# A change to a kernel

A Trainium2 kernel in raw Bass. Each change is traced through the code before it is run; then its result is given, and at the end why.

## The inputs

From the reference program:

~~~python
D_MODEL = 1024
BATCH = 1
SEQ = 256
DEPTH = 1
ATTN_HEAD_DIM = 64
ATTN_HEADS = D_MODEL // ATTN_HEAD_DIM
ATTN_KV_HEADS = ATTN_HEADS // 4
ATTN_GROUP = ATTN_HEADS // ATTN_KV_HEADS
WINDOW = 128
MLSTM_HEADS = 8
MLSTM_V_DIM = D_MODEL // MLSTM_HEADS
MLSTM_QK_DIM = MLSTM_V_DIM // 2
MLSTM_CHUNK = 64
CONV_WIDTH = 4
GATE_SOFTCAP = 15.0
D_FF = ((8 * D_MODEL // 3 + 127) // 128) * 128
FFN_RESIDUAL_WEIGHT = 0.5
NORM_EPS = 1e-6
SZ_AQ = ATTN_HEADS * ATTN_HEAD_DIM
SZ_AK = ATTN_KV_HEADS * ATTN_HEAD_DIM
SZ_AV = ATTN_KV_HEADS * ATTN_HEAD_DIM
SZ_MQ = MLSTM_HEADS * MLSTM_QK_DIM
SZ_MK = MLSTM_HEADS * MLSTM_QK_DIM
SZ_MV = MLSTM_HEADS * MLSTM_V_DIM
SZ_MO = MLSTM_HEADS * MLSTM_V_DIM
SZ_MI = MLSTM_HEADS
SZ_MF = MLSTM_HEADS
SZ_GATES = 2 * D_MODEL
F_OFFSET = SPLIT_POINTS[7]
IN_WIDTH = SPLIT_POINTS[8] + SZ_GATES
MEM_TOKENS = 256
EPS = 1e-6
GLA_HEADS = 4
GLA_DK = 64
GLA_DV = 128
GLA_GATE_RANK = 16
GLA_GATE_NORM = 16.0
GLA_CHUNK = 64
MLA_HEADS = 8
MLA_V = 64
def setup_inputs(seed=0):
    out = dict(first_inputs(seed))
    for name, value in second_inputs(seed + 1).items():
        if name != "x":
            out[name + "_2"] = value
    return out
def setup_inputs(seed=0):
    import zlib
    import numpy as np
    out = dict(_drawn_inputs(seed))
    spreads = {}
    factors = {'attn_sinks': 7.427,
     'mlstm_head_norm': 2.941,
     'norm_mix_2': 3.087,
     'gla_gate_b_2': 2.87,
     'gla_out_norm_2': 7.546,
     'mla_q_a_norm_2': 8.0,
     'mla_kv_a_norm_2': 8.0,
     'mla_q_norm_2': 8.0,
     'mla_k_norm_2': 8.0,
     'norm_xa_2': 8.0,
     'norm_mem_2': 8.0,
     'xa_q_norm_2': 8.0,
     'xa_k_norm_2': 8.0,
     'norm_ffn_2': 13.47,
     'ffn_conv_b_2': 18.749}
    for name, (base, spread) in spreads.items():
        noise = np.random.default_rng([zlib.crc32(name.encode()), seed]).standard_normal(out[name].shape)
        drawn = base * np.exp(spread * noise) if base else spread * noise
        out[name] = __import__('jax').numpy.asarray(drawn.astype(out[name].dtype))
    for name, factor in factors.items():
        out[name] = (out[name] * factor).astype(out[name].dtype)
    return out
~~~

## The kernel

This version passes the check below. Parts that the changes do not touch are left out, as marked.

~~~python
import numpy as np
import concourse.bass as bass
from concourse import mybir
from contextlib import ExitStack
P = 128
T = 256
TB = T // P
D = 1024
DC = D // P
FF = 2816
FC = FF // P
FP = FC // 2
SLAB = 11 * 256
VEC_LOADS, SMALL_LOADS = 27, 12
EPS = 1e-6
NEG = -1.0e30
C_ID, C_ONE = 0, 128
C_PREV, C_OWN, C_ZERO, C_OWN2 = 256, 384, 512, 768
C_RESET, C_GLA, C_HOT = 896, 1152, 1280
C_INV, C_EPS = 1344, 1360
C_ALL = 1361
V_FFN1, V_MIX, V_FFN2, V_FINAL, V_MIX2, V_XA, V_MEM, V_FFN3 = 0, 8, 16, 24, 32, 40, 48, 56
V_BQ, V_BK, V_BMQK, V_BMO, V_BG = 64, 72, 74, 82, 90
V_HEAD, V_GATEB, V_GLA, V_QA, V_KVA, V_XQ, V_XK, V_MLAQ, V_MLAK = 106, 114, 116, 117, 119, 120, 121, 122, 123
VEC0 = 124
V_FCW, V_FCB, V_MCONV = 128, 128 + 3 * FC, 128 + 4 * FC
VEC1 = 4 * FC + 32
V_FIN32 = 248
I_AQ, I_AK, I_AV, I_MQK, I_MV, I_MO, I_MI, I_G = 0, 1024, 1280, 1536, 2560, 3584, 4608, 4624
J_Q, J_K, J_V, J_ALR, J_OG, J_CQ, J_CKV, J_PE = 0, 256, 512, 1024, 1040, 1552, 1808, 1936
STAGES = [("f1u", 22, 22), ("f1d", 8, 4), ("wq", 4, 4), ("wkv", 2, 2), ("wmqk", 4, 4), ("wmv", 4, 4),
# ... lines 32 to 34 left out
def first_numbers():
    slab, acc, s, n = {}, {}, 0, 0
    for name, slabs, accs in STAGES:
        slab[name], acc[name] = s, n
        s, n = s + slabs, n + accs
# ... lines 40 to 46 stand in the diff
    ]
    found = {}
    for kind, signals, each, stages in kinds:
# ... lines 50 to 66 left out
    for sem, order in chains.items():
        base = 0
        for sig, n in order:
            found[sig] = (sem, base)
# ... lines 71 to 90 left out
def build(nc, A, consts, out):
    f32, f32r, i32 = mybir.dt.float32, mybir.dt.float32r, mybir.dt.int32
    ALU, ACT = mybir.AluOpType, mybir.ActivationFunctionType
    MUL, ADD, SUB, MAX, MIN = ALU.mult, ALU.add, ALU.subtract, ALU.max, ALU.min
    SLAB0, ACC0, SLABS = first_numbers()
    ctx = ExitStack()
    with ctx:
        def sb(name, shape, dt=f32, scope=ctx):
            return scope.enter_context(nc.sbuf_tensor(name, shape, dt))
        sems = {}
        def S(name):
            name = SHARED.get(name, (name, 0))[0]
            if name not in sems:
                sems[name] = ctx.enter_context(nc.semaphore("s_" + name))
            return sems[name]
        def signal(name, count):
            return S(name), SHARED.get(name, (name, 0))[1] + count
        raw = sb("raw", [P, 2, SLAB])
        half = sb("half", [P, 16])
        wh = sb("wh", [P, 2, SLAB], f32r)
        wl = sb("wl", [P, 2, SLAB], f32r)
        rest = sb("rest", [P, 16])
        xT = sb("xT", [P, DC, T])
        xn = sb("xn", [P, DC, T])
        sq = sb("sq", [P, 4, 512])
        cst = sb("cst", [P, C_ALL])
        vec = sb("vec", [P, 256])
        std = sb("std", [P, 512])
        rstd = sb("rstd", [P, 512])
        bav = sb("bav", [P, 256])
        with ExitStack() as sc:
            bmv = sb("bmv", [P, 1024], scope=sc)
# ... lines 123 to 127 left out
        nsink = sb("nsink", [P, 32])
        wif = sb("wif", [P, DC, 16])
        wifw = sb("wifw", [P, DC, 40])
        walr = sb("walr", [P, DC, 16])
        w2g = sb("w2g", [16, 256])
        bif = sb("bif", [8, 4])
        stmp = sb("stmp", [P, 2, 512])
        vv = sb("vv", [P, 4])
        root = sb("root", [P, 4])
# ... lines 137 to 140 left out
        gq96 = sb("gq96", [P, 96])
        gk32 = sb("gk32", [P, 32])
        gk1 = sb("gk1", [P, 1])
        posi = sb("posi", [P, TB], i32)
# ... lines 145 to 182 left out
        ah = sb("ah", [P, DC, T], f32r)
        al = sb("al", [P, DC, T], f32r)
        with ExitStack() as sc:
            xraw = sb("xraw", [P, TB, D], scope=sc)
# ... lines 187 to 218 left out
        with ExitStack() as sc:
# ... lines 220 to 223 left out
            with ExitStack() as s2:
                gpad = sb("gpad", [P, 2, T + 2], scope=s2)
                gcv = sb("gcv", [P, 512], scope=s2)
                vraw = sb("vraw", [P, 2, P], scope=s2)
# ... lines 228 to 259 left out
        L = [ctx.enter_context(nc.psum_tensor(f"acc{i}", [P, 512], f32)) for i in range(2)]
        Q = [ctx.enter_context(nc.psum_tensor(f"part{i}", [P, 512], f32)) for i in range(6)]
        ident = cst[:, C_ID:C_ID + P]
        ones = cst[:, C_ONE:C_ONE + P]
        eps = cst[:, C_EPS:C_EPS + 1]
        def col(n, lo=0, hi=P):
            return vec[lo:hi, n:n + 1]
        def pairs(t, j):
            return t[:, 2 * j:2 * j + 2, :].rearrange("p c t -> p (c t)")
        def rpair(t, j):
            return t[:, :, :].rearrange("p c t -> p (c t)")[:, bass.ds(j * 512, 512)]
        def f(ap):
            return ap.bitcast(f32)
# ... lines 273 to 278 stand in the diff
        M_HEADS = ((0, 1, 2), (3, 4, 5), (6, 7))
        M_BANKS = ((Q[2], Q[3]), (Q[4], Q[5]), (Q[0], Q[1]))
        alr = kr[0:16, :]
# ... lines 282 to 292 left out
        def loaded(eng, s, i=0):
            eng.wait_ge(*signal(f"raw{s % 2}", 16 * (s // 2 + 1) + 16 * i))
        def lo_ready(eng, s, i, half):
            eng.wait_ge(*signal("w_lo", 2 * s + half + 1 + 4 * i))
        def slab_used(eng, s, i=0, half=1):
            eng.wait_ge(*signal("w_used", 2 * s + half + 1 + 4 * i))
        def acc_freed(eng, n, i=0):
            eng.wait_ge(*signal(f"acc_free{n % 2}", n // 2 + 1 + i))
# ... lines 301 to 316 left out
        EXTRA = {SLAB0["w2"]: "pe", SLAB0["uq"]: "uq", SLAB0["ukv"]: "ukv"}
# ... lines 318 to 331 left out
        def split_hi(act, s, i=0, only=None):
            if s >= SLABS:
                return
            loaded(act, s, i)
            slot = s % 2
            if s in EXTRA:
                slab_used(act, s - 2)
                todo = parts(EXTRA[s], wh, slot)
                for n, (d, r) in enumerate(todo):
                    ins = nc.scalar.activation(d, r, ACT.Copy)
                ins.then_inc(S("w_hi"), 2)
                return
            nk, nw = shape_of(s)
            for half, (a, b) in enumerate(halves(nk)):
                if only is not None and half != only:
                    continue
                if s >= 2:
                    slab_used(act, s - 2, i, half if shape_of(s - 2) == (nk, nw) and s - 2 not in EXTRA else 1)
                nc.scalar.activation(wh[:, slot, a * nw:b * nw], raw[:, slot, a * nw:b * nw],
                                     ACT.Copy).then_inc(S("w_hi"), 1)
        def split_lo(dve, s, i=0, only=None):
            if s >= SLABS:
                return
            slot = s % 2
            if s in EXTRA:
                dve.wait_ge(*signal("w_hi", 2 * s + 2))
                for (d, r), (h, _) in zip(parts(EXTRA[s], wl, slot), parts(EXTRA[s], wh, slot)):
                    ins = nc.vector.tensor_tensor(d, r, f(h), SUB)
                ins.then_inc(S("w_lo"), 2)
                return
            nk, nw = shape_of(s)
            for half, (a, b) in enumerate(halves(nk)):
                if only is not None and half != only:
                    continue
                dve.wait_ge(*signal("w_hi", 2 * s + half + 1 + 4 * i))
                nc.vector.tensor_tensor(wl[:, slot, a * nw:b * nw], raw[:, slot, a * nw:b * nw],
                                        f(wh[:, slot, a * nw:b * nw]), SUB).then_inc(S("w_lo"), 1)
        block = ctx.enter_context(nc.Block())
# ... lines 370 to 376 stand in the diff
                if s >= 2:
                    sp.wait_ge(*signal("w_lo", 2 * s - 2 + 4 * i))
                nk, nw = shape_of(s)
                if kind == "pe":
                    d = raw[:, s % 2, 0:8 * 160].rearrange("p (k c) -> p k c", k=8)
                elif kind == "uq":
                    d = raw[:, s % 2, 0:1536].rearrange("p (k c) -> p k c", k=2)
                elif kind == "ukv":
                    d = raw[:, s % 2, 0:1024]
                else:
                    d = raw[:, s % 2, 0:nk * nw].rearrange("p (k c) -> p k c", k=nk)
                sp.dma_start(d, src).then_inc(S(f"raw{s % 2}"), 16)
            def many(name, w, first):
                s0, count = SLAB0[name], dict((n, c) for n, c, _ in STAGES)[name]
# ... lines 391 to 398 left out
            def gains_and_biases():
                rows = [(V_MIX, "mix_norm"), (V_FFN2, "ffn2_norm"),
                        (V_MIX2, "norm_mix_2"), (V_XA, "norm_xa_2"), (V_MEM, "norm_mem_2"), (V_FFN3, "norm_ffn_2"),
                        (V_GATEB, "gla_gate_b_2"), (V_GLA, "gla_out_norm_2"), (V_QA, "mla_q_a_norm_2"),
                        (V_KVA, "mla_kv_a_norm_2"), (V_XQ, "xa_q_norm_2"), (V_XK, "xa_k_norm_2")]
                todo = []
                for v, name in rows:
                    n = A[name].shape[1] // P
                    todo.append((vraw[v:v + n, 0, :], A[name][0].rearrange("(c p) -> c p", p=P)))
                todo.append((vraw[V_FINAL:V_FINAL + 8, 0, :], A["final_norm"].rearrange("(c p) -> c p", p=P)))
                todo.append((vraw[V_HEAD:V_HEAD + 8, 0, :], A["mlstm_head_norm"][0]))
                b = A["b_in"][0]
                for v, lo, n in ((V_BQ, I_AQ, 10), (V_BMQK, I_MQK, 8), (V_BMO, I_MO, 8), (V_BG, I_G, 16)):
                    todo.append((vraw[v:v + n, 0, :], b[lo:lo + n * P].rearrange("(c p) -> c p", p=P)))
                for v, name in ((V_MLAQ, "mla_q_norm_2"), (V_MLAK, "mla_k_norm_2")):
                    g = A[name]
                    todo += [(vraw[v:v + 1, 0, 0:96], g), (vraw[v:v + 1, 0, 96:112], g[:, 80:96]),
                             (vraw[v:v + 1, 0, 112:128], g[:, 64:80])]
# ... lines 417 to 435 stand in the diff
                        sp.dma_start(d, w[:, :, bass.ds(i * 256, 256)]).then_inc(S(f"raw{(s0 + r) % 2}"), 16)
                d = down_w.rearrange("(k p) c -> p k c", p=P)
                s0 = SLAB0[down]
                with sp.Fori(0, 4) as i:
                    for r in range(2):
                        load(s0 + r, i, d[:, 11 * r:11 * r + 11, bass.ds(i * 256, 256)])
# ... lines 442 to 445 left out
            for k in range(4):
                if k == 3:
                    sp.wait_ge(*signal("m_M", 1))
                    sp.dma_start(rows[0].rearrange("(h t) -> h t", h=8), Mx[:, :]).then_inc(S("rows_out"), 16)
                load(SLAB0["wmv"] + k, 0, win[:, :, I_MV + k * 256:I_MV + (k + 1) * 256])
            sp.wait_ge(*signal("rows_out", 16))
            sp.dma_start(w0[:, :, :].rearrange("p c t -> p (c t)"), rows.broadcast_to([P, 8 * T])).then_inc(S("rows_in"), 16)
# ... lines 453 to 457 left out
            sp.wait_ge(*signal("m_num", 3))
            sp.dma_start(memraw[:, :, :], A["mem_2"][0].rearrange("(b p) c -> p b c", p=P)).then_inc(S("mem_in"), 16)
            feed_forward("f2u", "f2d", A["ffn2_w_gate"][0], A["ffn2_w_up"][0], A["ffn2_w_down"][0])
            s0 = SLAB0["w2"]
# ... lines 462 to 476 left out
            for tb in range(TB):
                sp.wait_ge(*signal("resa", tb + 1))
                sp.wait_ge(*signal("resd", tb + 1))
# ... lines 480 to 482 left out
        def _(pe):
            mm = nc.tensor.matmul
# ... lines 485 to 499 left out
            def norm_spread(st):
                pe.wait_ge(*signal(st + "_rc", 1))
                last = 4 if st == "n5" else 2
                for n in range(last):
                    ins = mm(Q[0][:, n * P:(n + 1) * P], rcol[:, n:n + 1].broadcast_to([P, P]), ident,
                             start=n == 0, stop=n == last - 1, skip_group_check=True)
                ins.then_inc(S(st + "_sp"), 1)
# ... lines 507 to 511 left out
            def product(s, i, nk, n, xh, xl, k0=0, first=True, last=True, tokens=False,
                        before=None, width=P, part=None, used=(1, 1), nw=256, c0=0):
                o, slot = L[n % 2], s % 2
                for half, (ka, kb) in enumerate(halves(nk)):
# ... lines 516 to 518 left out
                    for k in range(ka, kb):
                        if before is not None:
                            before(k)
                        for m in range(2):
                            rows = P if m == 0 else width
                            dst = o[0:rows, m * T:(m + 1) * T]
# ... lines 525 to 535 left out
                            for q, (a, b) in enumerate(three):
                                ins = mm(dst, a, b, start=st and q == 0, stop=en_ and q == 2, skip_group_check=True)
                    if used[half]:
                        ins.then_inc(S("w_used"), used[half])
            def opening(name, st, xh, xl, extra=None):
# ... lines 541 to 546 stand in the diff
                    product(s + 1, 0, 8, n + 1, xh, xl, before=lambda k: (late(st)(k), extra(k)))
                else:
                    product(s + 1, 0, 8, n + 1, xh, xl, before=late(st))
            def by_pairs(name, st, xh, xl):
                s, n = SLAB0[name], ACC0[name]
# ... lines 552 to 562 stand in the diff
                        product(s + r, i, 8, n + r, ah, al)
                s, n = SLAB0[down], ACC0[down]
                for q in range(4):
                    open_acc(n + q)
                    for r in range(2):
                        if q == 0:
                            pe.wait_ge(*signal(up + "_hl", FP if r else 6))
                        product(s + 2 * q + r, 0, 11, n + q, hh, hl, k0=11 * r, first=r == 0, last=r == 1)
                        if between is not None:
                            between(q, r)
            def attention(st, units, scores, prob, probT, values, outputs):
# ... lines 574 to 591 left out
                def do_outputs(u):
# ... lines 593 to 596 left out
                    for lo, hi, o0, hs in outputs:
                        for b in range(units[u]):
# ... lines 599 to 601 left out
                            ins = mm(bank[lo:hi, o0:o0 + P * len(hs)], v, x, start=b == 0 and o0 == 0,
                                     stop=b == units[u] - 1, skip_group_check=True)
                    ins.then_inc(S(st + "_pv"), 1)
                return do_scores, do_transposes, do_outputs
# ... lines 606 to 629 stand in the diff
                open_acc(n + k)
                product(s + k, 0, 8, n + k, ah, al)
            s, n = SLAB0["wkv"], ACC0["wkv"]
            open_acc(n)
            product(s, 0, 8, n, ah, al)
# ... lines 635 to 735 left out
            def key_sums():
                pe.wait_ge(*signal("la_sq", 1))
                for b in range(TB):
                    mm(Q[1][:, b:b + 1], sq[:, 2, b * P:(b + 1) * P], ones[:, 0:1], start=b == 0, stop=True,
                       skip_group_check=True)
# ... lines 741 to 1022 left out
        def _(act):
            A_ = nc.scalar.activation
            def norm_part(st, g, ready, j, src=xT, xh=ah):
                ready(act, j)
                for c in (2 * j, 2 * j + 1):
                    ins = A_(xh[:, c, :], src[:, c, :], ACT.Copy, scale=col(g + c))
                ins.then_inc(S(st + "_hi"), 1)
                ins = A_(sq[:, j, :], pairs(src, j), ACT.Square, scale=1.0 / 32)
                if st == "n5":
                    for c in (2 * j, 2 * j + 1):
                        ins = A_(xn[:, c, :], src[:, c, :], ACT.Square, scale=col(V_FIN32 + c))
                ins.then_inc(S(st + "_sq"), 1)
            def norm_parts(st, g, ready):
                for j in range(4):
                    norm_part(st, g, ready, j)
# ... lines 1038 to 1043 left out
            def norm_root(st):
                if st == "n5":
                    act.wait_ge(*signal("n5_v", 1))
                    A_(root[:, 0:4], vv[:, 0:4], ACT.Sqrt).then_inc(S(st + "_sd"), 1)
                else:
                    act.wait_ge(*signal(st + "_ss", 1))
                    A_(root[:, 0:2], Q[0][:, T:T + 2], ACT.Sqrt, bias=eps).then_inc(S(st + "_sd"), 1)
            def from_accs(name):
                n = ACC0[name]
                return lambda e, j: acc_freed(e, n + j)
            def stage_loop(name, nslabs, evac, st=None):
                s, n = SLAB0[name], ACC0[name]
                def body(i, last):
                    for r in range(2):
                        if last and r == 1:
                            split_hi(act, s + 2 * i + 2)
                        else:
                            split_hi(act, s + r + 1, i)
                        if st is not None and isinstance(i, int) and i == 0 and r == 1:
                            norm_root(st)
                        if evac is not None:
# ... lines 1065 to 1078 stand in the diff
                        A_(sil[:, :], gcv[:, :], ACT.Silu).then_inc(S(up + "_si"), 1)
                    else:
                        acc_freed(act, n, i)
                        A_(sil[:, :], sil[:, :], ACT.Silu).then_inc(S(up + "_si"), 1)
                    if last:
                        split_hi(act, s + 2 * i + 3)
                    else:
# ... lines 1086 to 1094 stand in the diff
                    if q > 0:
                        split_hi(act, s + 2 * q + 1)
                        if part is not None:
                            part(q - 1)
                    if between is not None:
                        between(q)
                    split_hi(act, s + 2 * q + 2)
                if part is not None:
                    part(3)
            def attention(st, units, prob, probT, sinks=False):
                def exps(u):
                    for h in range(4):
                        act.wait_ge(*signal(st + "_mx", 4 * u + h + 1))
                        w = units[u] * P
                        A_(prob[:, u % 2, h, 0:w], prob[:, u % 2, h, 0:w], ACT.Exp, bias=rmx[:, u % 2, h:h + 1],
                           scale=-1.0, accum_out=rsm[:, u % 2, h:h + 1]).then_inc(S(st + "_ex"), 1)
# ... lines 1111 to 1113 left out
                def transposed(u):
                    act.wait_ge(*signal(st + "_tp", u + 1))
                    if u >= 1:
                        act.wait_ge(*signal(st + "_pv", u))
                    for b in range(units[u]):
# ... lines 1119 to 1156 stand in the diff
                name, v, dst, k = ("wmo", V_BMO, sigo, m - 8) if m < 12 else ("wg", V_BG, gate, m - 12)
                acc_freed(act, ACC0[name] + k)
                for half in range(2):
                    c = 2 * k + half
                    ins = A_(dst[:, c, :], stmp[:, k % 2, half * T:(half + 1) * T], ACT.Sigmoid, bias=col(v + c))
                ins.then_inc(S("sig"), 1)
            def m_weights(g):
# ... lines 1164 to 1167 left out
                A_(v, v, ACT.Exp, scale=-1.0).then_inc(S("m_w"), 1)
# ... lines 1169 to 1176 left out
            for m in range(MIX):
# ... lines 1178 to 1187 left out
                if m == 1:
# ... lines 1189 to 1191 left out
                    A_(ti[:, T:512], ti[:, T:512], ACT.Tanh, bias=bif[:, 3:4], scale=1.0 / 15).then_inc(S("if_use"), 1)
                    act.wait_ge(*signal("if_use", 1))
                    A_(lse[:, :], ti[:, T:512], ACT.Exp, scale=-15.0).then_inc(S("m_e"), 1)
                    act.wait_ge(*signal("m_e", 1))
                    A_(lse[:, :], lse[:, :], ACT.Ln, bias=1.0).then_inc(S("m_e"), 1)
# ... lines 1197 to 1229 left out
            def memory_hi(q):
                if q == 0:
                    act.wait_ge(*signal("mem_in", 16))
                    for b in range(TB):
                        if b:
                            act.wait_ge(*signal("mem_sq", b))
                        A_(stmp[:, :, :].rearrange("p a t -> p (a t)"), memraw[:, b, :], ACT.Square, scale=1.0 / 32,
                           accum_out=ms7[:, b:b + 1]).then_inc(S("mem_sq"), 1)
# ... lines 1238 to 1279 left out
            def values_in(j):
                b, g = j % 2, j // 2
                A_(by_head(vm[:, b, g * 256:(g + 1) * 256], 4), by_head(Q[2 + j][:, :], 4)[:, :, 64:P], ACT.Copy,
                   scale=akv[:, b:b + 1]).then_inc(S("vm"), 1)
# ... lines 1284 to 1422 left out
            def xa_exps(u):
                for h in range(4):
                    act.wait_ge(*signal("xa_mx", 4 * u + h + 1))
                    A_(prob2[:, u, h, :], prob2[:, u, h, :], ACT.Exp, bias=rmx[:, u, h:h + 1],
                       scale=-1.0, accum_out=rsm[:, u, h:h + 1]).then_inc(S("xa_ex"), 1)
# ... lines 1428 to 1462 left out
        def _(dve):
# ... lines 1464 to 1469 left out
            def norm_low(st, g, j, src=xT, xh=ah, xl=al):
                dve.wait_ge(*signal(st + "_hi", j + 1))
                for c in (2 * j, 2 * j + 1):
                    ins = V.scalar_tensor_tensor(xl[:, c, :], src[:, c, :], col(g + c), f(xh[:, c, :]), MUL, SUB)
                ins.then_inc(S(st + "_lo"), 1)
            def norm_lows(st, g):
                for j in range(4):
                    norm_low(st, g, j)
# ... lines 1478 to 1484 left out
            def norm_factor(st):
                dve.wait_ge(*signal(st + "_sd", 1))
                V.reciprocal(rcol[:, 0:2], root[:, 0:2]).then_inc(S(st + "_rc"), 1)
                dve.wait_ge(*signal(st + "_rc", 1))
                dve.wait_ge(*signal(st + "_sp", 1))
                V.tensor_copy(rstd[:, 0:T], Q[0][:, 0:T]).then_inc(S(st + "_rs"), 1)
                dve.wait_ge(*signal(st + "_rs", 1))
# ... lines 1492 to 1496 left out
            def stage_loop(name, nslabs, evac, st=None):
                s, n = SLAB0[name], ACC0[name]
                def body(i, last):
                    for r in range(2):
# ... lines 1501 to 1503 left out
                            split_lo(dve, s + r + 1, i)
                        if st is not None and isinstance(i, int) and i + r == 0:
# ... lines 1506 to 1520 stand in the diff
                                w = vec[:, bass.ds(V_FCW + j * FC + m + i * 2, 1)]
                                o, x = gcv[:, m * T:(m + 1) * T], gpad[:, m, j:j + T]
# ... lines 1523 to 1526 left out
                                else:
                                    dve.wait_ge(*signal(up + "_cv", 6 * i + 2 * j + m - 1))
                                    ins = V.scalar_tensor_tensor(o, x, w, o, MUL, ADD)
                                ins.then_inc(S(up + "_cv"), 1)
# ... lines 1531 to 1535 left out
                    dve.wait_ge(*signal(up + "_sr", i + 1))
                    V.tensor_tensor(hid[:, :], L[(n + 1) % 2][:, :], sil[:, :], MUL).then_inc(free_sem(n + 1), 1)
                    if last:
                        split_lo(dve, s + 2 * i + 3)
                    else:
# ... lines 1541 to 1548 stand in the diff
                for q in range(4):
                    if q > 0:
# ... lines 1551 to 1557 stand in the diff
                    if between is not None:
                        between(q)
                if low is not None:
                    low(3)
# ... lines 1562 to 1567 left out
            def attention(st, units, prob, scale, mask, yout, sink=None):
                def maxima(u):
# ... lines 1570 to 1573 left out
                    for h in range(4):
                        V.tensor_tensor_reduce(out=prob[:, u % 2, h, 0:w], in0=Q[h % 2][:, (h // 2) * 256:(h // 2) * 256 + w],
                                               in1=mask(units[u]), scale=-scale, scalar=sink(u, h) if sink else 3.0e38,
                                               op0=ADD, op1=MIN, accum_out=rmx[:, u % 2, h:h + 1]).then_inc(S(st + "_mx"), 1)
# ... lines 1578 to 1591 left out
                            .then_inc(S(st + "_pn"), 1)
                def leave(u):
                    dve.wait_ge(*signal(st + "_pv", u + 1))
                    yout(u, Q[4 + u % 2]).then_inc(S(st + "_yo"), 1)
# ... lines 1596 to 1613 stand in the diff
                V.memset(wifw[:, :, 8:32], 0.0)
                V.tensor_tensor(wifw[:, :, 0:8], wif[:, :, 0:8], gc, MUL)
                V.tensor_tensor(wifw[:, :, 32:40], wif[:, :, 8:16], gc, MUL).then_inc(S("narrow"), 1)
                V.tensor_copy(gk1[0:64, :], col(V_MLAK, 0, 64))
                V.memset(gk1[64:96, :], 1.0)
                V.tensor_scalar(bif[:, 2:4], bif[:, 0:2], 1.0 / 15, None, MUL).then_inc(S("if_b"), 1)
# ... lines 1620 to 1632 left out
                    link(V.scalar_tensor_tensor(ang[:, :, :], turn[:, :, :], -c, ang[:, :, :], MUL, ADD))
                link(V.tensor_scalar(quarter[:, :, :], ang[:, :, :], float(np.pi / 2), None, ADD))
                link(V.tensor_scalar(tmpr[:, :, :], quarter[:, :, :], float(np.pi), TWO_PI, ALU.is_gt, MUL))
# ... lines 1636 to 1642 stand in the diff
            def with_bias(name, dst, v):
                def evac(i, r):
                    k = 2 * i + r
                    scaled_out(name, k, dst(k))
# ... lines 1647 to 1698 left out
            def conv(c):
                part = std[:, (c % 2) * T:(c % 2 + 1) * T]
# ... lines 1701 to 2100 left out
            def low(j):
# ... lines 2102 to 2151 left out
            for j in range(2):
                dve.wait_ge(*signal("xo_hi", j + 1))
                V.tensor_tensor(pairs(ml, j), Q[2 + j][:, :], f(pairs(mh, j)), SUB).then_inc(S("xo_lo"), 1)
            for k in range(4):
# ... lines 2156 to 2159 left out
                V.tensor_tensor(pairs(xT, k), L[n % 2][:, :], pairs(xT, k), ADD).then_inc(free_sem(n), 1)
# ... lines 2161 to 2169 left out
        def _(pool):
            G = nc.gpsimd
            def norm_pairs(st):
                for j in range(1, 4):
                    pool.wait_ge(*signal(st + "_sq", j + 1))
                    if j > 1:
                        pool.wait_ge(*signal(st + "_ps", j - 1))
                    G.tensor_tensor(sq[:, 0, :], sq[:, 0, :], sq[:, j, :], ADD).then_inc(S(st + "_ps"), 1)
                    if st == "n5":
                        if j > 1:
                            pool.wait_ge(*signal("n5_ps2", j - 1))
                        G.tensor_tensor(pairs(xn, 0), pairs(xn, 0), pairs(xn, j), ADD).then_inc(S("n5_ps2"), 1)
            def feed_forward(up):
# ... lines 2183 to 2189 stand in the diff
            pool.wait_ge(*signal("n2_ss", 1))
            G.memset(mv[:, :, :, P:P + 1], 1.0)
            G.memset(pad[:, :, 0:3], 0.0).then_inc(S("pad0"), 1)
# ... lines 2193 to 2210 left out
def kernel(**inputs):
# ... lines 2212 to 2214 left out
    arrays, A = {}, {}
# ... lines 2216 to 2218 left out
        A[name] = nc.dram_tensor(f"in_{name}", a.shape, mybir.dt.from_np(a.dtype), kind="ExternalInput").ap()
    c = shape_constants()
    arrays["shape_constants"] = c
    consts = nc.dram_tensor("shape_constants", c.shape, mybir.dt.float32, kind="ExternalInput").ap()
# ... lines 2223 to 2226 left out
~~~

## The check

Each version is built for the chip and then run in the instruction-level simulator with its race detector on. The run must end, and the outputs must be finite and agree with the reference within bounds. A version can fail by a data race, a semaphore race, a deadlock, NaN or inf, wrong values, a read of memory that it has not written, or a refusal by the build. The simulator fills memory that was never written with NaN and refuses most reads of bytes that still belong to an earlier tile.

## Change 1, to the kernel above

~~~diff
--- before.py
+++ after.py
@@ -40,7 +40,8 @@
     return slab, acc, s
 def shared_signals():
     kinds = [
-        ("norm", ("hi", "lo", "sq", "ps", "ss"), (4, 4, 4, 3, 1), [(f"n{k}", 1) for k in (1, 2, 3, 5, 6, 8)]),
+        ("norm", ("hi", "lo"), (4, 4), [(f"n{k}", 1) for k in (1, 2, 3, 5, 6, 8)]),
+        ("norm", ("sq", "ps", "ss"), (4, 3, 1), [(f"n{k}", 1) for k in (2, 3, 5, 6, 8)]),
         ("norm", ("sd", "rc", "sp", "rs"), (1, 1, 1, 1), [(f"n{k}", 1) for k in (1, 2, 3, 5, 8)]),
         ("softmax", ("mx", "ex", "sc", "tp", "pt", "pv", "yo"), (4, 4, 1, 1, 1, 1, 1), [("at", 8), ("ml", 4), ("xa", 2)]),
         ("ff", ("hh", "hl", "si", "sr"), (1, 1, 1, 1), [("f1u", FP), ("f2u", FP), ("f3u", FP)]),
@@ -273,6 +274,7 @@
         def two_t(ap):
             return ap.rearrange("p (c t) -> p c t", c=2)
         qk = pad[:, :, 3:T + 3]
+        X_BANKS = (Q[1], Q[2], Q[3], Q[5])
         w0 = xn
         mtok = sq[:, :, :].rearrange("p a t -> p (a t)").rearrange("p (b f) -> p b f", b=TB)
         rows = nc.dram_tensor("rows", (1, 8 * T), f32, kind="Internal").ap()
@@ -370,7 +372,14 @@
         @block.sync
         def _(sp):
             sp.dma_start(cst[:, 0:256], consts[:, 0:256]).then_inc(S("ident"), 16)
-            sp.dma_start(xraw[:, :, :], A["x"][0].rearrange("(b p) c -> p b c", p=P)).then_inc(S("x_in"), 16)
+            xrows = A["x"][0].rearrange("(b p) c -> p b c", p=P)
+            gate1 = A["ffn1_w_gate"][0].rearrange("(k p) c -> p k c", p=P)
+            for half in range(2):
+                for j in (2 * half, 2 * half + 1):
+                    c = slice(j * 256, (j + 1) * 256)
+                    sp.dma_start(xraw[:, :, c], xrows[:, :, c]).then_inc(S(f"x_in{j}"), 16)
+                sp.dma_start(raw[:, 0, half * 1024:(half + 1) * 1024].rearrange("p (k c) -> p k c", k=4),
+                             gate1[:, 4 * half:4 * half + 4, 0:256]).then_inc(S("raw0" if half else "raw_first"), 16)
             win = A["w_in"][0].rearrange("(k p) c -> p k c", p=P)
             win2 = A["w_in_2"][0].rearrange("(k p) c -> p k c", p=P)
             def load(s, i, src, kind=None):
@@ -417,19 +426,37 @@
                 todo.append((vraw[0:3 * FC, 1, :], A["ffn_conv_w_2"][0].rearrange("j (c p) -> (j c) p", p=P)))
                 todo.append((vraw[3 * FC:4 * FC, 1, :], A["ffn_conv_b_2"][0].rearrange("(c p) -> c p", p=P)))
                 todo.append((vraw[4 * FC:4 * FC + 32, 1, :], A["mlstm_conv"][0].rearrange("j (c p) -> (j c) p", p=P)))
-                for d, s in todo:
-                    sp.dma_start(d, s).then_inc(S("vec_in"), 16)
                 assert len(todo) == VEC_LOADS
+                return [("vec_in", d, r) for d, r in todo]
+            def small_tables():
+                todo = [(bav[:, :], A["b_in"][:, I_AV:I_AV + 256].broadcast_to([P, 256])),
+                        (bmv[:, :], A["b_in"][:, I_MV:I_MV + 1024].broadcast_to([P, 1024])),
+                        (nsink[:, 0:16], A["attn_sinks"].broadcast_to([P, 16]))]
+                for b in range(TB):
+                    todo.append((posi[:, b:b + 1], A["positions_2"][0, b * P:(b + 1) * P].rearrange("(p a) -> p a", a=1)))
+                todo += [(gq96[:, :], A["mla_q_norm_2"].broadcast_to([P, 96])),
+                         (gk32[:, :], A["mla_k_norm_2"][:, 64:96].broadcast_to([P, 32])),
+                         (wif[:, :, :], win[:, :, I_MI:I_MI + 16]),
+                         (walr[:, :, :], win2[:, :, J_ALR:J_ALR + 16]),
+                         (w2g[:, :], A["gla_gate_w2_2"][0])]
+                for k in range(2):
+                    todo.append((bif[:, k:k + 1], A["b_in"][0, I_MI + 8 * k:I_MI + 8 * k + 8].rearrange("(p a) -> p a", a=1)))
+                assert len(todo) == SMALL_LOADS
+                return [("small_in", d, r) for d, r in todo]
             def feed_forward(up, down, gate_w, up_w, down_w):
                 g = gate_w.rearrange("(k p) c -> p k c", p=P)
                 u = up_w.rearrange("(k p) c -> p k c", p=P)
                 s0 = SLAB0[up]
                 if s0 == 0:
-                    load(0, 0, g[:, :, 0:256])
                     load(1, 0, u[:, :, 0:256])
+                    load(2, 0, g[:, :, 256:512])
                     sp.dma_start(cst[:, 256:C_ALL], consts[:, 256:C_ALL]).then_inc(S("consts"), 16)
-                    gains_and_biases()
-                with sp.Fori(1 if s0 == 0 else 0, FP) as i:
+                    tables = gains_and_biases() + small_tables()
+                    for k in range(3, 10):
+                        load(k, 0, (g, u)[k % 2][:, :, k // 2 * 256:(k // 2 + 1) * 256])
+                        for sem, d, r in tables[6 * (k - 3):6 * (k - 2)]:
+                            sp.dma_start(d, r).then_inc(S(sem), 16)
+                with sp.Fori(5 if s0 == 0 else 0, FP) as i:
                     for r, w in ((0, g), (1, u)):
                         sp.wait_ge(*signal("w_lo", 2 * (s0 + r) - 2 + 4 * i))
                         d = raw[:, (s0 + r) % 2, 0:2048].rearrange("p (k c) -> p k c", k=8)
@@ -541,6 +568,9 @@
                 s, n = SLAB0[name], ACC0[name]
                 open_acc(n)
                 product(s, 0, 8, n, xh, xl, before=normed_input(st))
+                if st == "n1":
+                    product(s + 1, 0, 8, n + 1, xh, xl, before=lambda k: k == 4 and norm_spread(st))
+                    return
                 norm_sums(st)
                 open_acc(n + 1)
                 if extra is not None:
@@ -552,11 +582,9 @@
                 for k in range(4):
                     open_acc(n + k)
                     product(s + k, 0, 8, n + k, xh, xl, before=normed_input(st) if k == 0 else None)
-            def feed_forward(up, down, st, then=None, between=None):
+            def feed_forward(up, down, st, between=None):
                 s, n = SLAB0[up], ACC0[up]
                 opening(up, st, ah, al)
-                if then is not None:
-                    then()
                 with pe.Fori(1, FP) as i:
                     for r in range(2):
                         pe.wait_ge(free_sem(n + r), (n + r - 2) // 2 + 1 + i)
@@ -606,24 +634,32 @@
             pe.wait_ge(*signal("ident", 16))
             pe.wait_ge(*signal("g1_in", 16))
             nc.tensor.transpose(Q[4][:, 0:8], g1raw[0:8, :], cst[0:8, C_ID:C_ID + 8]).then_inc(S("g1_ps"), 1)
-            pe.wait_ge(*signal("x_in", 16))
-            def transpose_in(src, st, banks=Q[0:4]):
-                for j in range(4):
+            def turning(n):
+                for _ in range(n):
+                    mm(Q[0][:, 0:P], ident, ident, start=True, stop=True, skip_group_check=True)
+            def transpose_in(src, st, banks, pieces=range(4)):
+                for j in pieces:
                     for c in range(2):
                         for b in range(TB):
                             o = (c * TB + b) * P
                             k = 2 * j + c
                             ins = nc.tensor.transpose(banks[j][:, o:o + P], src[:, b, k * P:(k + 1) * P], ident)
                     ins.then_inc(S(st), 1)
-            transpose_in(xraw, "x_ps")
-            def gains_in():
-                pe.wait_ge(*signal("consts", 16))
-                pe.wait_ge(*signal("vec_in", 16 * VEC_LOADS))
-                pe.wait_ge(*signal("g1_ok", 1))
-                nc.tensor.transpose(Q[4][:, 0:VEC0], vraw[0:VEC0, 0, :], cst[0:VEC0, C_ID:C_ID + VEC0])
-                nc.tensor.transpose(Q[4][:, P:P + VEC1], vraw[0:VEC1, 1, :], cst[0:VEC1, C_ID:C_ID + VEC1])\
-                    .then_inc(S("vec_ps"), 1)
-            feed_forward("f1u", "f1d", "n1", then=gains_in)
+            turning(2)
+            for j in range(4):
+                pe.wait_ge(*signal(f"x_in{j}", 16))
+                transpose_in(xraw, "x_ps", X_BANKS, (j,))
+                if j % 2:
+                    turning(3)
+            def gains_in(q, r):
+                if (q, r) == (0, 0):
+                    pe.wait_ge(*signal("consts", 16))
+                    pe.wait_ge(*signal("vec_in", 16 * VEC_LOADS))
+                    pe.wait_ge(*signal("g1_ok", 1))
+                    nc.tensor.transpose(Q[4][:, 0:VEC0], vraw[0:VEC0, 0, :], cst[0:VEC0, C_ID:C_ID + VEC0])
+                    nc.tensor.transpose(Q[4][:, P:P + VEC1], vraw[0:VEC1, 1, :], cst[0:VEC1, C_ID:C_ID + VEC1])\
+                        .then_inc(S("vec_ps"), 1)
+            feed_forward("f1u", "f1d", "n1", between=gains_in)
             opening("wq", "n2", ah, al)
             s, n = SLAB0["wq"], ACC0["wq"]
             for k in (2, 3):
@@ -1065,14 +1101,14 @@
                             slab_used(act, s + r, i)
                             evac(i, r)
                 looped(act, nslabs // 2, body, peel=st is not None and nslabs > 2)
-            def feed_forward(up, down, st, conv=False, then=None, part=None, between=None):
+            def feed_forward(up, down, st, conv=False, part=None, between=None):
                 s, n = SLAB0[up], ACC0[up]
                 def body(i, last):
                     if last:
                         split_hi(act, s + 2 * i + 2)
                     else:
                         split_hi(act, s + 2, i)
-                    if isinstance(i, int) and i == 0:
+                    if isinstance(i, int) and i == 0 and st != "n1":
                         norm_root(st)
                     if conv:
                         act.wait_ge(*signal(up + "_cv", 6 * i + 6))
@@ -1086,9 +1122,8 @@
                         split_hi(act, s + 3, i)
                     acc_freed(act, n + 1, i)
                     A_(rpair(hh, i), hid[:, :], ACT.Copy).then_inc(S(up + "_hh"), 1)
-                    if then is not None and isinstance(i, int) and i == 0:
-                        then()
-                split_hi(act, s + 1)
+                if st != "n1":
+                    split_hi(act, s + 1)
                 looped(act, FP, body, peel=True)
                 s = SLAB0[down]
                 for q in range(4):
@@ -1119,38 +1154,51 @@
                         ins = A_(probT[:, b, :], Q[2 + b][:, :], ACT.Copy)
                     ins.then_inc(S(st + "_pt"), 1)
                 return exps, transposed
-            def x_ready(e, j):
-                e.wait_ge(*signal("x_ok", j + 1))
+            def split_hi_first(half):
+                if half:
+                    loaded(act, 0)
+                nc.scalar.activation(wh[:, 0, half * 1024:(half + 1) * 1024], raw[:, 0, half * 1024:(half + 1) * 1024],
+                                     ACT.Copy).then_inc(S("w_hi"), 1)
             act.dma_start(g1raw[:, :], A["ffn1_norm"][0].rearrange("(c p) -> c p", p=P)).then_inc(S("g1_in"), 16)
-            split_hi(act, 0)
+            act.wait_ge(*signal("ident", 16))
+            A_(root[:, 2:4], ones[:, 0:2], ACT.Sqrt).then_inc(S("roots"), 1)
             act.wait_ge(*signal("g1_ok", 1))
-            norm_parts("n1", V_FFN1, x_ready)
+            def first_hi(j):
+                act.wait_ge(*signal("x_ps", j + 1))
+                for c in range(2):
+                    ins = A_(ah[:, 2 * j + c, :], X_BANKS[j][:, c * T:(c + 1) * T], ACT.Copy, scale=col(V_FFN1 + 2 * j + c))
+                ins.then_inc(S("n1_hi"), 1)
+            first_hi(0)
+            first_hi(1)
+            act.wait_ge(*signal("raw_first", 16))
+            split_hi_first(0)
+            first_hi(2)
+            split_hi_first(1)
+            first_hi(3)
+            split_hi(act, 1)
+            for b in range(TB):
+                if b:
+                    act.wait_ge(*signal("x_sq", b))
+                A_(stmp[:, :, :].rearrange("p a t -> p (a t)"), xraw[:, b, :], ACT.Square, scale=1.0 / 32,
+                   accum_out=vv[:, b:b + 1]).then_inc(S("x_sq"), 1)
+            act.wait_ge(*signal("x_sq", 2))
+            act.wait_ge(*signal("roots", 1))
+            A_(root[:, 0:2], vv[:, 0:2], ACT.Sqrt, bias=eps).then_inc(S("n1_sd"), 1)
             win = A["w_in"][0].rearrange("(k p) c -> p k c", p=P)
             win2 = A["w_in_2"][0].rearrange("(k p) c -> p k c", p=P)
-            def small(dst, src):
-                act.dma_start(dst, src).then_inc(S("small_in"), 16)
-            small(bav[:, :], A["b_in"][:, I_AV:I_AV + 256].broadcast_to([P, 256]))
-            small(bmv[:, :], A["b_in"][:, I_MV:I_MV + 1024].broadcast_to([P, 1024]))
-            small(nsink[:, 0:16], A["attn_sinks"].broadcast_to([P, 16]))
-            for b in range(TB):
-                small(posi[:, b:b + 1], A["positions_2"][0, b * P:(b + 1) * P].rearrange("(p a) -> p a", a=1))
-            small(gq96[:, :], A["mla_q_norm_2"].broadcast_to([P, 96]))
-            small(gk32[:, :], A["mla_k_norm_2"][:, 64:96].broadcast_to([P, 32]))
-            small(wif[:, :, :], win[:, :, I_MI:I_MI + 16])
-            small(walr[:, :, :], win2[:, :, J_ALR:J_ALR + 16])
-            small(w2g[:, :], A["gla_gate_w2_2"][0])
-            small(bif[:, 0:1], A["b_in"][0, I_MI:I_MI + 8].rearrange("(p a) -> p a", a=1))
-            small(bif[:, 1:2], A["b_in"][0, I_MI + 8:I_MI + 16].rearrange("(p a) -> p a", a=1))
-            act.wait_ge(*signal("consts", 16))
-            def sines():
+            def sines(q):
+                if q != 3:
+                    return
                 act.wait_ge(*signal("angles", 1))
                 for half in range(2):
                     c = slice(16 * half, 16 * half + 16)
                     A_(cosT[:, :, c], quarter[:, :, :], ACT.Sin)
                     ins = A_(sinT[:, :, c], ang[:, :, :], ACT.Sin, scale=1.0 if half else -1.0)
                 ins.then_inc(S("sines"), 1)
-            feed_forward("f1u", "f1d", "n1", then=sines,
-                         part=lambda j: norm_part("n2", V_MIX, from_accs("f1d"), j))
+            def with_gains(e, j):
+                acc_freed(e, ACC0["f1d"] + j)
+                e.wait_ge(*signal("gains", 1))
+            feed_forward("f1u", "f1d", "n1", between=sines, part=lambda j: norm_part("n2", V_MIX, with_gains, j))
             stage_loop("wq", 4, None, st="n2")
             stage_loop("wkv", 2, None)
             def sigmoid(m):
@@ -1506,15 +1554,20 @@
                             norm_factor(st)
                         evac(i, r)
                 looped(dve, nslabs // 2, body, peel=st is not None and nslabs > 2)
-            def feed_forward(up, down, st, conv=False, then=None, low=None, between=None):
+            def feed_forward(up, down, st, conv=False, low=None, between=None):
                 s, n = SLAB0[up], ACC0[up]
                 def body(i, last):
                     if isinstance(i, int) and i == 0:
-                        split_lo(dve, s + 2)
-                        norm_factor(st)
+                        if st == "n1":
+                            norm_factor(st)
+                        else:
+                            split_lo(dve, s + 2)
+                            norm_factor(st)
                     slab_used(dve, s, i)
                     gdst = gpad[:, :, 2:T + 2] if conv else two_t(sil[:, :])
                     V.tensor_tensor(gdst, two_t(L[n % 2][:, :]), factor, MUL).then_inc(free_sem(n), 1)
+                    if st == "n1" and isinstance(i, int) and i == 0:
+                        split_lo(dve, s + 2)
                     if conv:
                         for j in range(3):
                             for m in range(2):
@@ -1541,8 +1594,6 @@
                         split_lo(dve, s + 3, i)
                     dve.wait_ge(*signal(up + "_hh", i + 1))
                     V.tensor_tensor(rpair(hl, i), hid[:, :], f(rpair(hh, i)), SUB).then_inc(S(up + "_hl"), 1)
-                    if then is not None and isinstance(i, int) and i == 0:
-                        then()
                 split_lo(dve, s + 1)
                 looped(dve, FP, body, peel=True)
                 s, n = SLAB0[down], ACC0[down]
@@ -1551,7 +1602,8 @@
                         split_lo(dve, s + 2 * q + 1)
                     split_lo(dve, s + 2 * q + 2)
                     slab_used(dve, s + 2 * q + 1)
-                    V.scalar_tensor_tensor(pairs(xT, q), L[(n + q) % 2][:, :], 1.0 if conv else 0.5, pairs(xT, q),
+                    V.scalar_tensor_tensor(pairs(xT, q), L[(n + q) % 2][:, :], 1.0 if conv else 0.5,
+                                           X_BANKS[q][:, :] if st == "n1" else pairs(xT, q),
                                            MUL, ADD).then_inc(free_sem(n + q), 1)
                     if low is not None and q > 0:
                         low(q - 1)
@@ -1596,18 +1648,26 @@
                 return maxima, divide, leave
             dve.wait_ge(*signal("g1_ps", 1))
             V.tensor_copy(vec[:, 0:8], Q[4][:, 0:8]).then_inc(S("g1_ok"), 1)
-            for j in range(4):
-                dve.wait_ge(*signal("x_ps", j + 1))
-                V.tensor_copy(pairs(xT, j), Q[j][:, :]).then_inc(S("x_ok"), 1)
             dve.wait_ge(*signal("g1_ok", 1))
-            dve.wait_ge(*signal("x_ok", 4))
-            split_lo(dve, 0)
-            norm_lows("n1", V_FFN1)
-            def narrow_inputs():
+            def first_low(j):
+                dve.wait_ge(*signal("n1_hi", j + 1))
+                for c in range(2):
+                    k = 2 * j + c
+                    ins = V.scalar_tensor_tensor(al[:, k, :], X_BANKS[j][:, c * T:(c + 1) * T], col(V_FFN1 + k), f(ah[:, k, :]), MUL, SUB)
+                ins.then_inc(S("n1_lo"), 1)
+            first_low(0)
+            first_low(1)
+            split_lo(dve, 0, only=0)
+            first_low(2)
+            split_lo(dve, 0, only=1)
+            first_low(3)
+            def narrow_inputs(q):
+                if q != 0:
+                    return
                 dve.wait_ge(*signal("vec_ps", 1))
                 V.tensor_copy(vec[:, 8:VEC0], Q[4][:, 8:VEC0])
                 link(V.tensor_copy(vec[:, P:P + VEC1], Q[4][:, P:P + VEC1]))
-                V.tensor_scalar(vec[:, V_FIN32:V_FIN32 + 8], vec[:, V_FINAL:V_FINAL + 8], 1.0 / 32, None, MUL)
+                V.tensor_scalar(vec[:, V_FIN32:V_FIN32 + 8], vec[:, V_FINAL:V_FINAL + 8], 1.0 / 32, None, MUL).then_inc(S("gains"), 1)
                 link(V.tensor_tensor(vec[:, V_MIX2:V_MIX2 + 8], vec[:, V_MIX2:V_MIX2 + 8], vec[:, V_FINAL:V_FINAL + 8], MUL))
                 dve.wait_ge(*signal("small_in", 16 * SMALL_LOADS))
                 gc = vec[:, V_MIX:V_MIX + 8].rearrange("p (c a) -> p c a", a=1).broadcast_to([P, 8, 8])
@@ -1636,7 +1696,7 @@
                 link(V.tensor_tensor(quarter[:, :, :], quarter[:, :, :], tmpr[:, :, :], SUB))
                 V.tensor_scalar(quarter[:, :, :], quarter[:, :, :], BOUND, -BOUND, MIN, MAX)
                 V.tensor_scalar(ang[:, :, :], ang[:, :, :], BOUND, -BOUND, MIN, MAX).then_inc(S("angles"), 1)
-            feed_forward("f1u", "f1d", "n1", then=narrow_inputs, low=lambda j: norm_low("n2", V_MIX, j))
+            feed_forward("f1u", "f1d", "n1", between=narrow_inputs, low=lambda j: norm_low("n2", V_MIX, j))
             def scaled_out(name, k, dst):
                 slab_used(dve, SLAB0[name] + k)
                 V.tensor_tensor(dst, two_t(L[(ACC0[name] + k) % 2][:, :]), factor, MUL).then_inc(free_sem(ACC0[name] + k), 1)
@@ -2183,7 +2243,6 @@
                 with pool.Fori(0, FP) as i:
                     pool.wait_ge(*signal(up + "_si", i + 1))
                     G.tensor_tensor(two_t(sil[:, :]), two_t(sil[:, :]), factor, MUL).then_inc(S(up + "_sr"), 1)
-            norm_pairs("n1")
             feed_forward("f1u")
             norm_pairs("n2")
             pool.wait_ge(*signal("n2_ps", 3))
~~~

### Trace

1. The diff, in order.
- `shared_signals`: n1 leaves the `sq`, `ps`, `ss` chains and stays in `hi`, `lo`, `sd`, `rc`, `sp`, `rs`.
- `X_BANKS = (Q[1], Q[2], Q[3], Q[5])` is new.
- sync queue: x arrives as four column pieces on `x_in0..3`; slab 0 as two halves, on `raw_first` and `raw0`.
- sync queue: slabs 1 to 9 are unrolled, with 39 tables dealt among them; `consts` now follows `load(2, ...)`; the Fori starts at 5.
- PE: the n1 opening has no `norm_sums`, and `norm_spread` sits at k == 4 of slab 1; there are `turning` matmuls into Q[0]; `gains_in` moves to the down stage.
- ACT: first products come from PSUM, `split_hi_first`, row squares into `vv`, a Sqrt into `root`; the small loads and `act.wait_ge(*signal("consts", 16))` are gone; `sines` moves to q == 3; `with_gains` is new.
- DVE: `first_low`, reordered splits, residual from X_BANKS, `narrow_inputs` at q == 0.
- Pool: `norm_pairs("n1")` is removed.

2. Does each user of n1's dropped signals go too? Pool's `norm_pairs("n1")` is removed, PE's opening returns before `norm_sums(st)`, and ACT's `norm_root` is guarded by `st != "n1"`. The printed users of `n1_sq`, `n1_ps` and `n1_ss` are gone. `n1_hi` and `n1_lo` still get four increments each, from `first_hi(0..3)` and `first_low(0..3)`, as the chain says.

3. Slab 0 counts. Half 0 puts 16 on `raw_first`, half 1 puts 16 on `raw0`. `loaded(act, 0)` waits for `raw0` at 16*(0+1) = 16, and `split_hi_first(0)` comes after `act.wait_ge(*signal("raw_first", 16))`. Slab 2 then takes `raw0` to 32, matching 16*(2//2+1). The halves are 4*256 = 1024 columns each, equal to `half * 1024`. Separate semaphores keep the two loads from filling one another's count.

4. Unrolled loads. k runs 3 to 9: k = 3 is u at pair 1, k = 4 is g at pair 2, k = 9 is u at pair 4. The Fori starts at i = 5, slab 10, waiting for `w_lo` at -2 + 20 = 18, which is 2*10-2. Tables: 3+2+5+2 = 12 small and 27 vector loads, 39 in all; seven batches of six hold 42. All are issued.

5. Can the start deadlock? `load(2)` waits for `w_lo` 2. That needs DVE's two splits of slab 0, which need `w_hi` 2 and `n1_hi` 3. Those need `x_ps` 3, hence `x_in0..2`, `ident` and `g1_ok`. All these DMAs precede `load(2)` or sit on ACT's queue. No cycle appears. On PE, `norm_spread` at k == 4 waits for `n1_rc`, from the reciprocal in DVE's `norm_factor`, which waits only for ACT's `n1_sd`; DVE has already done `split_lo(dve, s + 1)`. That path runs, too.

6. PSUM. x lies in Q[1], Q[2], Q[3], Q[5]. `turning` and `norm_spread` write Q[0], the gains go to Q[4]. ACT reads bank j, and DVE reads bank j only after `n1_hi` j+1. While DVE reads j, ACT may read j+1, a different bank. The Trainium skill's PSUM page makes even read against read in one bank and quadrant a collision, so this separation matters; it holds. The residual at `down` reads X_BANKS[q] long after ACT's last use, which `n1_hi` had ordered.

7. Row squares. `xraw[:, b, :]` covers partition p, token b*128+p, all 1024 columns. ACT has waited for `x_ps` 4, and PE reaches that after all four `x_in` waits, so xraw is complete. `vv[:, b]` becomes sum(x^2)/1024; the order to the Sqrt is `x_sq` 2. The `stmp` rewrite at b = 1 follows `x_sq` 1. `root[:, 2:4]` from the warming Sqrt is disjoint from `root[:, 0:2]`, and `ones` is columns 128 to 255, inside the `ident` load.

8. Who writes the bias of the new Sqrt? The line is `A_(root[:, 0:2], vv[:, 0:2], ACT.Sqrt, bias=eps)`, with `eps = cst[:, C_EPS:C_EPS + 1]` and C_EPS = 1360. The `ident` load writes `cst[:, 0:256]` only. Column 1360 is written by `sp.dma_start(cst[:, 256:C_ALL], ...)`, signalling `consts`. The removed ACT line `act.wait_ge(*signal("consts", 16))` stood ahead of the old `feed_forward`, and hence of the old `norm_root("n1")`.

9. Is there another path from `consts` to this Sqrt? ACT's waits before it are `ident` 16, `g1_ok` 1, `x_ps` 1 to 4, `raw_first` 16, `raw0` 16, slab 1's `raw1` 16, `x_sq` 1 and 2, `roots` 1. Their producers are PE's early transposes (behind the x DMAs), DVE's g1 copy, the `ident` and slab 0 and 1 DMAs, and ACT itself. None waits for `consts`. The only printed PE wait for `consts` is now in `gains_in`, at the down stage. The suspicion stands: an SBUF write and an ACT read of column 1360 have nothing between them.

10. Which comes first in time? `consts` is issued after `load(2)`, itself held for `w_lo` 2. That comes about one DVE split after slab 0's `w_hi` 2. Slab 2's 1 MiB and about 0.57 MB of constants then follow slab 1's 1 MiB, near 7 to 8 µs by the DMA page's rates. ACT meanwhile waits for slab 1 and does two splits and two 1024-wide squares, near 7 µs. The two are close. Should the read win, it reads memory not yet written, which the check refuses; should the write win, the values are right but still unordered. The missing order holds on either schedule.

11. Remaining places. `gains` gets one increment, after V_FIN32, and `link` on the copy before it orders the vec writes; `with_gains` waits for it before V_MIX is read. DVE's `narrow_inputs(0)` comes before `low(0)` at q = 1, so its own read is later, too. `sines` at q == 3 waits for `angles`, made at DVE's q == 0: no cycle. What shares bytes with bmv and the other scoped tables is in left-out lines.

12. Weighing. Counts, banks and the start-up order close. The fault that every schedule meets is the unordered pair on `cst[:, 1360]`: the `consts` DMA write against the Sqrt's bias read. The race detector should report it; an unwritten read is the alternative if the read is judged first. The forecast is a data race.

Verdict before the run: it fails with a data race (chance of passing: 5 in 100).

### Result

The version was refused by the build.

~~~text
AssertionError: scalar_tensor_tensor: in0 and in1 cannot both be in PSUM; an instruction reads at most one non-scalar input from PSUM (copy one to SBUF first)
  line 2283, in kernel: build(nc, A, consts, out)
  line 1510, in build: @block.vector
  line 1699, in _: feed_forward("f1u", "f1d", "n1", between=narrow_inputs, low=lambda j: norm_low("n2", V_MIX, j))
  line 1605, in feed_forward: V.scalar_tensor_tensor(pairs(xT, q), L[(n + q) % 2][:, :], 1.0 if conv else 0.5,
~~~

## Trying a fix

The message says that `scalar_tensor_tensor` got `in0` and `in1` both in PSUM. In DVE's `feed_forward("f1u", ...)` the residual takes `L[(n + q) % 2]`, a `psum_tensor`, and, since the change, `X_BANKS[q][:, :]`, made of `Q` banks. The line `X_BANKS[q][:, :] if st == "n1" else pairs(xT, q)` set it off; `first_low` passes, as its `in1` is `f(ah)` in SBUF. One operand must reach SBUF. Copying x into `xT` at each q restores the removed copy away from the opening, and `x_ok` orders it before the residual. A second fault, found by steps 8 and 9, is mended too: the n1 Sqrt reads `eps`, column 1360, without a wait for `consts` at 16.

~~~diff
--- before.py
+++ after.py
@@ -1184,4 +1184,5 @@
             act.wait_ge(*signal("x_sq", 2))
             act.wait_ge(*signal("roots", 1))
+            act.wait_ge(*signal("consts", 16))
             A_(root[:, 0:2], vv[:, 0:2], ACT.Sqrt, bias=eps).then_inc(S("n1_sd"), 1)
             win = A["w_in"][0].rearrange("(k p) c -> p k c", p=P)
@@ -1603,6 +1604,8 @@
                     split_lo(dve, s + 2 * q + 2)
                     slab_used(dve, s + 2 * q + 1)
-                    V.scalar_tensor_tensor(pairs(xT, q), L[(n + q) % 2][:, :], 1.0 if conv else 0.5,
-                                           X_BANKS[q][:, :] if st == "n1" else pairs(xT, q),
+                    if st == "n1":
+                        V.tensor_copy(pairs(xT, q), X_BANKS[q][:, :]).then_inc(S("x_ok"), 1)
+                        dve.wait_ge(*signal("x_ok", q + 1))
+                    V.scalar_tensor_tensor(pairs(xT, q), L[(n + q) % 2][:, :], 1.0 if conv else 0.5, pairs(xT, q),
                                            MUL, ADD).then_inc(free_sem(n + q), 1)
                     if low is not None and q > 0:
~~~

Each residual now has one PSUM input, and its `xT` input is complete by `x_ok` at q + 1. The four increments match the old count. The new wait closes no cycle: `consts` follows `load(2)`, which needs only `w_lo` 2, made from splits that ACT has already fed. The refusal came before any simulation, so a race in left-out lines, such as a table over reused bytes, may still show. A pass is more likely than not. Chance of passing: 73 in 100.

The patched version passed the check.

The pass shows that the build accepts the residual and that the check finds nothing else; the patched version was not run on a chip. The patch cures the fault for the check. It gives up part of the change: x goes through `xT` again, by four DVE copies in the down stage. Copying the accumulator to SBUF instead would also meet the rule. No run shows that the check would have reported the missing wait.

## Why change 1 failed

The deciding rule is a limit on one instruction: a VectorE instruction may take at most one tensor input from PSUM. The Trainium skill's PSUM page states it too. Before the change the residual's second input was `pairs(xT, q)`, which DVE had filled from the banks at the start.

The second fault rests on another rule: a read of bytes that a DMA writes must be ordered after that DMA's completion, for example by a wait for its full count on the reading engine or through another engine that waited for it. The removed ACT wait gave it to every later use of `eps`.

On a chip. The build refuses this version, so no program exists and nothing reaches a chip.

The trace in hindsight. Step 6 missed the fault. Of the residual it says "reads X_BANKS[q] long after ACT's last use", and it tests bank sharing and order only. Whether the operand pair is legal was never checked, though the printed lines that make `L` and `Q` settle it.

Step 12 ranked a run-time race first, and a build refusal comes before any run. The race of steps 8 to 10, on the `bias=eps` read of `cst[:, 1360]`, follows from the printed waits, but no run showed it. The patched version does not have it, since ACT waits for `consts` at 16 before that Sqrt.

The counts in steps 3 and 4 stand on recounting: 27 plus 12 loads, and slab 10 at `w_lo` 18.

To carry over. When a change lets a VectorE instruction read a tensor straight from PSUM instead of from an SBUF copy, look up where each of its other tensor inputs is allocated; two PSUM tensor inputs are refused, however well the accesses are ordered.
